# A change to a kernel

A Trainium2 kernel in raw Bass. Each change is traced through the code before it is run; then its result is given, and at the end why.

## The inputs

From the reference program:

~~~python
D_MODEL = 2048
BATCH = 1
SEQ = 256
DEPTH = 2
N_MIXERS = 4
EPS = 1e-6
SSM_D_INNER = 2 * D_MODEL
SSM_HEAD_DIM = 64
SSM_N_HEADS = SSM_D_INNER // SSM_HEAD_DIM
SSM_N_GROUPS = 8
SSM_HEADS_PER_GROUP = SSM_N_HEADS // SSM_N_GROUPS
SSM_D_STATE = 128
SSM_CONV = 4
SSM_CHUNK = 128
SSM_CONV_DIM = SSM_D_INNER + 2 * SSM_N_GROUPS * SSM_D_STATE
SSM_IN_DIM = SSM_D_INNER + SSM_CONV_DIM + SSM_N_HEADS
NSA_N_HEADS = 16
NSA_HEAD_DIM = D_MODEL // NSA_N_HEADS
NSA_KV_GROUPS = 4
NSA_HEADS_PER_GROUP = NSA_N_HEADS // NSA_KV_GROUPS
NSA_KV_DIM = NSA_KV_GROUPS * NSA_HEAD_DIM
NSA_CMP_STRIDE = 16
NSA_CMP_BLOCK = 2 * NSA_CMP_STRIDE
NSA_CMP_HIDDEN = 256
NSA_SEL_BLOCK = 64
NSA_TOP_N = 16
NSA_WINDOW = 512
NSA_Q_BLOCK = 32
NSA_IN_DIM = NSA_N_HEADS * NSA_HEAD_DIM + 6 * NSA_KV_DIM + 3 * NSA_N_HEADS
NSA_FORCE = 1e4
GDN_QK_HEADS = 16
GDN_V_HEADS = 32
GDN_HEAD_DIM = 128
GDN_KEY_DIM = GDN_QK_HEADS * GDN_HEAD_DIM
GDN_VAL_DIM = GDN_V_HEADS * GDN_HEAD_DIM
GDN_CONV = 4
~~~

The reference program's inputs, by name, type and shape:

~~~text
x: float32 [1, 256, 2048]
mix_norm: float32 [2, 2048]
ffn_norm: float32 [2, 2048]
ssm_w_in: float32 [1, 2048, 10304]
ssm_conv_w: float32 [1, 4, 6144]
ssm_conv_b: float32 [1, 6144]
ssm_dt_bias: float32 [1, 64]
ssm_a_log: float32 [1, 64]
ssm_d: float32 [1, 64]
ssm_norm: float32 [1, 4096]
ssm_w_out: float32 [1, 4096, 2048]
nsa_w_in: float32 [1, 2048, 5168]
nsa_q_norm: float32 [1, 128]
nsa_k_norm: float32 [1, 128]
nsa_cmp_pos: float32 [1, 32, 128]
nsa_cmp_k_w1: float32 [1, 4096, 256]
nsa_cmp_k_w2: float32 [1, 256, 128]
nsa_cmp_v_w1: float32 [1, 4096, 256]
nsa_cmp_v_w2: float32 [1, 256, 128]
nsa_w_out: float32 [1, 2048, 2048]
gdn_w_in: float32 [0, 2048, 12352]
gdn_conv_w: float32 [0, 4, 8192]
gdn_a_log: float32 [0, 32]
gdn_dt_bias: float32 [0, 32]
gdn_norm: float32 [0, 128]
gdn_w_out: float32 [0, 4096, 2048]
sgu_w_in: float32 [0, 2048, 8192]
sgu_norm: float32 [0, 4096]
sgu_w_s: float32 [0, 16, 128, 128]
sgu_b_s: float32 [0, 16, 128]
sgu_w_out: float32 [0, 4096, 2048]
ffn_w_gu: float32 [2, 2048, 11264]
ffn_conv_w: float32 [2, 3, 5632]
ffn_conv_b: float32 [2, 5632]
ffn_w_down: float32 [2, 5632, 2048]
~~~

## The kernel

This version passes the check below. Parts that the changes do not touch are left out, as marked.

~~~python
from contextlib import ExitStack
import numpy as np
import concourse.bass as bass
from concourse import mybir
P = 128
T = 256
L = 128
D_TILES = 2048 // P
RING = 4
UNIT = 8
WARM = 16
EPS = 1e-6
GROUPS = 8
GH = 8
HD = 64
XT_G = 4
HEADS = GROUPS * GH
S_TILES = XT_G * GROUPS
FFN_TILES = 5632 // P
KVG = 4
HPG = 4
NCMP = T // 16 - 1
CMP_L = 32
CMP_N = 2 * KVG * NCMP
KVS_ORDER = [0, 1, 2, 3, 8, 9, 10, 11, 4, 5, 6, 7, 12, 13, 14, 15]
CMP_GAPS = [3, 4, 5, 5, 6, 7, 8, 8, 9, 10, 11, 11, 12, 13, 14, 14]
FOLD_BANK = [2, 6]
NEG = -1e30
# ... lines 29 to 35 left out
CONST = {}
# ... lines 37 to 45 left out
    def __init__(self, before, blocks, tiles, dram, first_tile=0, per_body=2, banks=None, together=1, first_banks=None):
# ... lines 47 to 52 left out
        self.body = per_body * len(self.cuts)
# ... lines 54 to 70 left out
        self.order, at = [], 0
# ... lines 72 to 89 left out
def trunk(nc, x_in, consts_in, head_in, w_ssm_in, w_ssm_out, w_gu0, w_gu1, w_down0, w_down1, w_nsa_in,
          w_cmp, w_cmp2, w_nsa_out, out):
    ph = {}
    last = None
    for name, blocks, tiles, dram, *more in (
# ... lines 95 to 100 left out
        if name == "kvs":
            last = ph[name] = Woven(last, blocks, tiles, dram, [9 + m for m in KVS_ORDER], CMP_GAPS, w_cmp)
        else:
            last = ph[name] = Phase(last, blocks, tiles, dram, *more)
# ... lines 105 to 107 left out
    with ctx:
        def sb(name, shape, dt=F32, on=None):
            return (on or ctx).enter_context(nc.sbuf_tensor(name, shape, dt))
# ... lines 111 to 116 left out
        xn = sb("xn", [P, D_TILES, 2 * T], F32R)
        cst = sb("cst", [P, N_CONST])
        ones = sb("ones", [P, P])
        ident = sb("ident", [P, P])
# ... lines 121 to 154 left out
        with ExitStack() as st:
            with ExitStack() as st2:
                cin = [sb(f"cin{i}", [P, CMP_L * CMP_N], F32R, st2) for i in range(2)]
            o_nsa = sb("o_nsa", [P, D_TILES, 2 * T], F32R, st)
            kv = sb("kv", [P, 24, T], F32, st)
            q = sb("q", [P, D_TILES, T], F32, st)
            chid = sb("chid", [P, 4, KVG * NCMP], F32, st)
            w2 = sb("w2", [P, 4, P], F32, st)
# ... lines 163 to 176 stand in the diff
            nm = sb("nm", [P, HPG, 6], F32, st)
            den = sb("den", [P, HPG, 6], F32, st)
            cf = sb("cf", [P, HPG, 6], F32, st)
            cin_f = [q[:, 8 * i:8 * i + 8].rearrange("p a t -> p (a t)")[:, 0:CMP_L * KVG * NCMP].rearrange(
                "p (l g n) -> p l g n", l=CMP_L, g=KVG) for i in range(2)]
            ksq = [q[:, 2 * n:2 * n + 2].rearrange("p a t -> p (a t)") for n in range(4)]
            kcsq = q[:, 8, 0:KVG * NCMP]
            halves = [q[0:CMP_N, 9 + i] for i in range(2)]
# ... lines 185 to 195 stand in the diff
            if p.first_banks and isinstance(i, int) and i == 0:
                return ps[p.first_banks[k]]
# ... lines 198 to 214 left out
        xn_rounded, xn_ready = sem("xn_rounded"), sem("xn_ready")
# ... lines 216 to 235 left out
        kdiag_ready, kbc_done = sem("kdiag_ready"), sem("kbc_done")
        ksq_ready, kss_done, kstd_ready, krs_ready, k_ready = sem("ksq_ready"), sem("kss_done"), sem("kstd_ready"), sem("krs_ready"), sem("k_ready")
        kqn_ready, vt_done, vt_ready = sem("kqn_ready"), sem("vt_done"), sem("vt_ready")
        gexp_ready, gsig_step, gt_done, gt_ready = sem("gexp_ready"), sem("gsig_step"), sem("gt_done"), sem("gt_ready")
        qsq_ready, qss_done, qstd_ready, rq_step = sem("qsq_ready"), sem("qss_done"), sem("qstd_ready"), sem("rq_step")
        floor_set, mask_zero, mask_ready = sem("floor_set"), sem("mask_zero"), sem("mask_ready")
        cmp_masked, cmp_max = sem("cmp_masked"), sem("cmp_max")
        staged, scores_done, masked, nm_ready, exp_done = sem("staged"), sem("scores_done"), sem("masked"), sem("nm_ready"), sem("exp_done")
        den_step, cf_ready, probs_ready, turned_p, pt0_ready = sem("den_step"), sem("cf_ready"), sem("probs_ready"), sem("turned_p"), sem("pt0_ready")
        o_done, pt1_ready, o_rounded, o_ready = sem("o_done"), sem("pt1_ready"), sem("o_rounded"), sem("o_ready")
        def loop(eng, first, n, body):
# ... lines 247 to 250 left out
            elif n - first > 2:
# ... lines 252 to 260 left out
            n_scaled += ph[name].tiles
        XN_READY = [4, 4 + D_TILES, 4 + 2 * D_TILES, 4 + 3 * D_TILES]
# ... lines 263 to 269 stand in the diff
            body(0)
            body(1)
            with eng.Fori(2, KVG) as g:
                body(g)
            for v in range(8):
                attend(KVG - 1, v)
        block = ctx.enter_context(nc.Block())
        @block.sync
        def _(sp):
# ... lines 279 to 303 left out
            sp.wait_ge(out_stored, 16 * D_TILES)
        @block.scalar
        def _(act):
            act.dma_start(cst[:, 0:D_TILES], consts_in[:, 0:D_TILES]).then_inc(gains_landed, 16)
# ... lines 308 to 324 left out
            def stream_std(n):
                act.wait_ge(ssum_done, n + 1)
                act.activation(rstd[:], ps[2][:, 0:T], ACT.Sqrt, scale=1.0 / (D_TILES * P), bias=eps[:, 0:1]).then_inc(std_ready, 1)
            for c in range(4):
                act.wait_ge(x_landed[c], 16)
                act.activation(xsq[c][:], resid[:, 4 * c:4 * c + 4], ACT.Square).then_inc(xsq_ready, 1)
# ... lines 331 to 377 left out
            def scan_decay(g, half):
                act.wait_ge(cum_masked, g + 1)
                for h in DECAY_HEADS[half]:
                    for c in range(2):
                        last = act.activation(wcum[:, h, c], wcum[:, h, c], ACT.Exp, bias=tk[:, 2 + c, bass.ds(g * GH + h, 1)])
# ... lines 383 to 455 left out
            def ffn(l, p_gu, p_down):
                def body(j, nxt):
                    jj = j + l * FFN_TILES
                    gate_at = 2 if is_body(j, 0) else 1
                    for v in range(4):
# ... lines 461 to 465 left out
                        if v == gate_at + 1:
                            act.wait_ge(tile_out, p_gu.tile0 + 1 + 2 * j)
                            act.wait_ge(gate_act, jj)
                            act.activation(gcv[:], gpad[:, 2:2 + T], ACT.Identity,
                                           scale=cst[:, bass.ds(j * 3 + (CONST["ffn_conv_w"] + 3 * l * FFN_TILES + 2), 1)],
                                           bias=cst[:, bass.ds(j + (CONST["ffn_conv_b"] + l * FFN_TILES), 1)]).then_inc(gconv_begun, 1)
# ... lines 472 to 475 left out
                        if v == 3:
                            take_cross(p_gu, j, 1)
                            act.wait_ge(h_formed, jj + 1)
                            act.activation(hid[:, bass.ds(j, 1), 0:T], up[:].rearrange("p (o t) -> p o t", o=1), ACT.Copy).then_inc(hid_rounded, 1)
# ... lines 480 to 496 left out
            act.activation(gate[:], gate[:], ACT.Exp, scale=-1.0).then_inc(gexp_ready, 1)
            def cin_round(i):
                act.wait_ge(cin_formed, i + 1)
                act.activation(cin[i][:, 0:CMP_L * CMP_N].rearrange("p (l n) -> p l n", l=CMP_L)[:, :, 0:KVG * NCMP],
                               cin_f[i].rearrange("p l g n -> p l (g n)"), ACT.Copy).then_inc(cin_rounded, 1)
# ... lines 502 to 508 stand in the diff
            def cmp_copy(i):
                act.wait_ge(unit_used, p.unit0 + p.inner_at[8 * i + 7] + 1)
# ... lines 511 to 518 left out
                act.activation(kvt[:, g].rearrange("p a d -> p (a d)"), ps[2 + g][:], ACT.Copy).then_inc(vt_ready, 1)
            p = ph["kvs"]
            steps = {4: lambda: key_square(0), 5: lambda: key_square(1), 8: lambda: key_square(2), 9: lambda: key_square(3),
                     10: lambda: cmp_silu(0), 11: key_std}
            for v in range(p.body):
# ... lines 524 to 530 stand in the diff
                    if p.ends(0)[v] in steps:
                        steps[p.ends(0)[v]]()
                for i in range(2):
                    if v == p.inner_at[8 * i + 7]:
                        cmp_copy(i)
            def exps(G, h):
                u = h % 3
                act.wait_ge(nm_ready, G * HPG + (h + 1))
                for b in range(3):
                    for c in range(2):
                        rows = prc[:, u, c, 0:NCMP] if b == 0 else prs[u][:, b - 1, 0:L] if c == 0 else prs[u][:, b - 1, L:3 * L]
                        last = act.activation(rows, rows, ACT.Exp, scale=rq[:, c, h:h + 1],
                                              bias=nm[:, h, 2 * b + c:2 * b + c + 1], accum_out=den[:, h, 2 * b + c:2 * b + c + 1])
                last.then_inc(exp_done, 1)
            def pt0_copy(G, h):
                act.wait_ge(turned_p, G * HPG + (h + 1))
                act.activation(pts[h % 2][:, 0, 0:3 * L], ps[6][:, 0:3 * L], ACT.Copy)
                act.activation(pts[h % 2][0:NCMP, 0, 3 * L:4 * L], ps[6][0:NCMP, 3 * L:4 * L], ACT.Copy).then_inc(pt0_ready, 1)
            def o_round(G, h):
                act.wait_ge(o_done, G * HPG + (h + 1))
# ... lines 551 to 566 left out
            def q_body(g):
                p = ph["q"]
                for v in range(p.body):
# ... lines 570 to 580 left out
                    elif v == 2:
                        values_turned(3)
                        act.wait_ge(kcmp_done, 1)
                        act.activation(kcsq, ps[6][:, 0:KVG * NCMP], ACT.Square).then_inc(ksq_ready, 1)
                    elif v == 4:
                        act.wait_ge(kss_done, 2)
                        act.activation(krc[:], ps[6][:, P:P + KVG * NCMP], ACT.Sqrt, scale=1.0 / P,
                                       bias=eps[:, 0:1]).then_inc(kstd_ready, 1)
            def last_attend(G, v):
                attend(G, v)
                if v in LATE_UNITS:
                    round_unit(ph["nsa_out"].unit0 + RING + LATE_UNITS.index(v), UNIT)
            q_bodies(act, q_body, last_attend)
            out_tiles(ph["nsa_out"], 3)
# ... lines 595 to 601 stand in the diff
                acc = bank(p, i, k)
                before = p.bank_age
                if p.first_banks and is_body(i, 1):
                    pe.wait_ge(tile_out, p.tile0)
                elif cut == 0 and not (p.first_banks and is_body(i, 0)) and (not isinstance(i, int) or t + i * p.per_body >= before):
                    pe.wait_ge(tile_out, t - before + 1 + i * p.per_body)
# ... lines 608 to 613 stand in the diff
                mm.then_inc(unit_used, 1)
            def cmp_unit(p, v, u):
                i, slot = u // 8, (p.unit0 + v) % RING
# ... lines 617 to 621 left out
                for b in range(4):
# ... lines 623 to 626 left out
                    mm = pe.matmul(acc, rows, lo, start=False, stop=(l == CMP_L - 1))
                mm.then_inc(unit_used, 1)
            def cmp_fold(i):
# ... lines 630 to 633 left out
                for f in range(2):
                    mm = pe.matmul(ps[FOLD_BANK[i]][:, f * KVG * NCMP:(f + 1) * KVG * NCMP], halves[i][:, f * P:(f + 1) * P],
                                   fold[0:CMP_N], start=True, stop=True)
                mm.then_inc(cmp_folded, 1)
            def stream_norm(n):
                pe.wait_ge(ssq_step, D_TILES * n)
                pe.matmul(ps[2][:, 0:T], ones[:], ssq[:], start=True, stop=True).then_inc(ssum_done, 1)
            def gemm_first(n, p):
# ... lines 642 to 652 stand in the diff
                    for v in range(p.body):
                        gemm_unit(p, i, v, x, n)
                loop(pe, first, p.n, body)
# ... lines 656 to 658 left out
            for c in range(4):
                pe.wait_ge(xsq_ready, c + 1)
                for m in range(4):
                    mm = pe.matmul(ps[2][:, 0:T], ones[:], xsq[c][:, m], start=(c + m == 0), stop=(c + m == 6))
# ... lines 663 to 669 stand in the diff
                pe.wait_ge(wend_ready, 1)
                for a, src in enumerate((wcum[0:HEADS, 4, 0], wcum[0:HEADS, 4, 1], wcum[0:HEADS, 6, 0], wcum[0:HEADS, 6, 1],
                                         wcum[0:HEADS, 7, 0])):
                    mm = pe.transpose(ps[3][:, a * HEADS:(a + 1) * HEADS], src, ident[0:HEADS, 0:HEADS])
                mm.then_inc(tk_formed, 1)
            def scan_turn(g):
# ... lines 676 to 680 left out
                for c in range(2):
                    cut = slice(c * L, (c + 1) * L)
# ... lines 683 to 685 left out
                pe.transpose(ps[4][:, 2 * L:3 * L], bc[:, 0, 0:L], ident[:]).then_inc(turned, 1)
# ... lines 687 to 690 left out
            def scan_y(g):
# ... lines 692 to 694 left out
                for h in range(GH):
# ... lines 696 to 699 left out
                    mm = pe.matmul(y[:, L:T], xw[:, xh], cex[:, h], start=False, stop=True)
                mm.then_inc(y_done, 1)
# ... lines 702 to 728 left out
            def spacer(at, x):
                pe.matmul(ps[at][:, 0:T], ones[:], x, start=True, stop=True)
            def ffn(l, p_gu, p_down):
# ... lines 732 to 736 left out
                gemm(p_gu, xn, first=3)
                for v in range(p_down.body):
# ... lines 739 to 741 left out
                    gemm_unit(p_down, 0, v, hid)
                gemm(p_down, hid, first=1)
            ffn(0, ph["gu0"], ph["down0"])
            gemm_first(2, ph["kvc"])
            gemm(ph["kvc"], xn, first=1)
            gemm(ph["gates"], xn)
            def key_sums():
                pe.wait_ge(ksq_ready, 4)
                for a in range(4 * KVG):
# ... lines 751 to 757 stand in the diff
            def turn_values(g):
                pe.wait_ge(tile_out, ph["kvs"].tile0 + 12 + g + 1)
                pe.wait_ge(k_ready, g + 1)
                for a in range(4):
                    tile = (12, 20)[a // 2] + g
                    mm = pe.transpose(ps[2 + g][:, a * P:(a + 1) * P], kv[:, tile, (a % 2) * L:(a % 2 + 1) * L], ident[:])
                mm.then_inc(vt_done, 1)
            p = ph["kvs"]
            steps = {9: lambda: cmp_fold(0), 10: key_sums, 13: key_scales}
            for v in range(p.body):
                if p.order[v][0] is None:
                    cmp_unit(p, v, p.order[v][1])
                else:
                    gemm_unit(p, 0, v, xn)
# ... lines 772 to 775 left out
            def compressed():
                pe.wait_ge(w2_landed, 16)
                pe.wait_ge(chid_ready, 2)
                for m in range(2):
                    mm = pe.matmul(ps[6][:, 0:KVG * NCMP], w2[:, m], chid[:, m], start=(m == 0), stop=(m == 1))
                mm.then_inc(kcmp_done, 1)
                for g in range(KVG):
                    for m in range(2):
                        mm = pe.matmul(ps[7][0:NCMP, g * P:(g + 1) * P], chid[:, 2 + m, g * NCMP:(g + 1) * NCMP], w2[:, 2 + m],
# ... lines 785 to 796 stand in the diff
                for h in range(HPG):
                    for c in range(2):
                        a = c * HPG + h
                        mm = pe.matmul(ps[6][:, a:a + 1], qsq[:, h, c * L:(c + 1) * L], ones[:, 0:1], start=True, stop=True)
                mm.then_inc(qss_done, 1)
# ... lines 802 to 815 stand in the diff
                pe.wait_ge(probs_ready, G * HPG + (h + 1))
                pe.wait_ge(pt0_ready, G * HPG + h)
                pe.wait_ge(pt1_ready, G * HPG + h)
                for b in range(2):
                    for a in range(3):
                        pe.transpose(ps[6 + b][:, a * L:(a + 1) * L], prs[u][:, b, a * L:(a + 1) * L], ident[:])
                    mm = pe.transpose(ps[6 + b][0:NCMP, 3 * L:4 * L], prc[:, u, b, 0:NCMP], ident[:])
                mm.then_inc(turned_p, 1)
            def outputs(G, h):
                o, pth = ps[4 + h % 2], pts[h % 2]
# ... lines 826 to 828 left out
                if not isinstance(G, int) or G * HPG + h >= 2:
                    pe.wait_ge(o_ready, G * HPG + (h - 1))
# ... lines 831 to 839 stand in the diff
                if v < 4:
                    scores(G, v)
# ... lines 842 to 845 left out
            def q_body(g):
                if is_body(g, 1):
                    pe.wait_ge(k_ready, 5)
                for v in range(ph["q"].body):
                    gemm_unit(ph["q"], g, v, xn)
                    if not is_body(g, 0):
                        attend(g - 1, v)
                    elif v == 0:
                        turn_values(1)
                        turn_values(2)
                    elif v == 1:
                        turn_values(3)
                        compressed()
# ... lines 859 to 865 stand in the diff
                if v == 0:
                    pe.wait_ge(o_ready, UNIT)
                if v == EARLY_UNITS[2]:
                    pe.wait_ge(masked, D_TILES)
                if v in EARLY_UNITS:
                    gemm_unit(ph["nsa_out"], 0, EARLY_UNITS.index(v), o_nsa)
            q_bodies(pe, q_body, last_attend)
# ... lines 873 to 879 stand in the diff
        def _(dve):
            TT, TS, STT = dve.tensor_tensor, dve.tensor_scalar, dve.scalar_tensor_tensor
            def split_unit(c, n, i=0, step=0):
# ... lines 883 to 886 left out
                TT(w_lo[:, slot, 0:n * P], raw[:, slot, 0:n * P], w_hi[:, slot, 0:n * P].bitcast(F32), ALU.subtract).then_inc(unit_split, 1)
            def tile_sum(p, i, k, dst, n=T):
                dve.wait_ge(cross_copied, p.tile0 + k + 1 + i * p.per_body)
                summed = TT(dst, bank(p, i, k)[:, 0:n], cross[:, (p.tile0 + k) % 2, 0:n], ALU.add)
                if p.tile0 in SCALED:
                    summed.then_inc(raw_sum, 1)
                    dve.wait_ge(raw_sum, SCALED[p.tile0] + k + 1 + i * p.per_body)
                    TT(dst, dst, rstd[:] if len(dst.shape) == 2 else rstd[:].unsqueeze(1), ALU.mult).then_inc(tile_out, 1)
                else:
                    summed.then_inc(tile_out, 1)
            def stream_rstd(n):
                dve.wait_ge(std_ready, n + 1)
                dve.reciprocal(rstd[:], rstd[:]).then_inc(rstd_ready, 1)
# ... lines 900 to 903 left out
            def scaled(k):
                TT(xy[k][:], xg[k][:], rstd[:].unsqueeze(1).broadcast_to([P, 4, T]), ALU.mult).then_inc(xy_ready, 1)
            def rest(k):
                dve.wait_ge(xn_rounded, k + 1)
                TT(xn[:, 4 * k:4 * k + 4, T:2 * T], xy[k][:], xn[:, 4 * k:4 * k + 4, 0:T].bitcast(F32), ALU.subtract).then_inc(xn_ready, 1)
            dve.wait_ge(gains_landed, 16)
            for c in range(4):
                dve.wait_ge(x_landed[c], 16)
                for m in range(4):
                    last = TS(xg[c][:, m], resid[:, 4 * c + m], col("mix_norm", 4 * c + m), None, ALU.mult)
                last.then_inc(xg_ready, 1)
# ... lines 915 to 926 left out
            def dt_body(i, nxt):
# ... lines 928 to 931 left out
                STT(h[0], ps[0][0:HEADS, 0:T], hc[:, 0:1], cross[0:HEADS, 0], ALU.add, ALU.add).then_inc(tile_out, 1)
# ... lines 933 to 974 left out
            def scan_xdt(g):
# ... lines 976 to 978 left out
                for c in range(2):
                    last = TT(xdt[:, c].rearrange("p (h d) -> p h d", h=GH), ps[2 + c][:].rearrange("p (h d) -> p h d", h=GH), per_head(c, g), ALU.mult)
# ... lines 981 to 983 left out
            def scan_w(g):
                dve.wait_ge(decay_ready, 3 * g + 3)
                dve.wait_ge(sbt_ready, g + 1)
                for c in range(2):
                    last = TT(wcum[:, :, c], wcum[:, :, c], sbt[:, c * L:(c + 1) * L].unsqueeze(1).broadcast_to([P, GH, L]), ALU.mult)
                last.then_inc(w_ready, 1)
            def scan_yz(g):
                dve.wait_ge(y_done, g + 1)
                dve.wait_ge(xd_ready, g + 1)
                for b in range(2):
                    pair = yz[:, 2 * b:2 * b + 2].rearrange("p a t -> p (a t)")
                    last = TT(pair, ps[2 + b][:], pair, ALU.add)
# ... lines 996 to 999 left out
            def scan_norm(g):
# ... lines 1001 to 1003 left out
                for t in range(XT_G):
                    last = STT(yz[:, t], yz[:, t], cst[:, bass.ds(g * XT_G + (CONST["ssm_norm"] + t), 1)], grs[:], ALU.mult, ALU.mult)
# ... lines 1006 to 1047 left out
            def out_tiles(p, n):
                def body(i, nxt):
                    for v in range(p.body):
# ... lines 1051 to 1058 left out
                        if v in p.ends(i):
# ... lines 1060 to 1064 left out
                            TT(row, row, cross[:, t], ALU.add).then_inc(resid_step, 1)
                            dve.wait_ge(resid_step, RESID[p.tile0] + k + 1 + i * p.per_body)
                            TT(row, bank(p, i, k)[:, 0:T], row, ALU.add).then_inc(tile_out, 1)
# ... lines 1068 to 1071 left out
            def ffn(l, p_gu, p_down):
                dve.memset(gpad[:, 0:2], 0.0).then_inc(gpad_set, 1)
                dve.wait_ge(gpad_set, l + 1)
                def body(j, nxt):
                    jj = j + l * FFN_TILES
                    gate_at = 2 if is_body(j, 0) else 1
                    for v in range(4):
# ... lines 1079 to 1084 left out
                        if v == gate_at + 1:
                            dve.wait_ge(gconv_begun, jj + 1)
                            for a in (1, 0):
                                STT(gcv[:], gpad[:, a:a + T], cst[:, bass.ds(j * 3 + (CONST["ffn_conv_w"] + 3 * l * FFN_TILES + a), 1)],
                                    gcv[:], ALU.mult, ALU.add).then_inc(gtap, 1)
                                if a:
                                    dve.wait_ge(gtap, jj * 2 + 1)
                        if v == 3:
# ... lines 1093 to 1096 left out
                            TT(up[:], up[:], gact[:], ALU.mult).then_inc(h_formed, 1)
                            dve.wait_ge(hid_rounded, jj + 1)
                            row = hid[:, bass.ds(j, 1)].rearrange("p o t -> p (o t)")
                            TT(row[:, T:2 * T], up[:], row[:, 0:T].bitcast(F32), ALU.subtract).then_inc(hid_ready, 1)
# ... lines 1101 to 1104 left out
            def plain_tiles(p, dst):
                def body(i, nxt):
                    for v in range(p.body):
# ... lines 1108 to 1110 left out
                        if v in p.ends(i):
                            tile_sum(p, i, p.ends(i)[v], dst(i * p.per_body + p.ends(i)[v]))
                bodies(dve, p, body)
# ... lines 1114 to 1123 stand in the diff
                    a = CONST["pos"] + 16 * half
                    last = TT(cin_f[i][:, 16 * half:16 * half + 16, g],
                              kv[:, 4 * i + g].rearrange("p (n l) -> p l n", l=16)[:, :, half:half + NCMP],
                              cst[:, a:a + 16].unsqueeze(2).broadcast_to([P, 16, NCMP]), ALU.add)
                if g == KVG - 1:
                    last.then_inc(cin_formed, 1)
            def cin_rest(i):
                n = KVG * NCMP
                both = cin[i][:, 0:CMP_L * CMP_N].rearrange("p (l n) -> p l n", l=CMP_L)
                dve.wait_ge(cin_rounded, i + 1)
                TT(both[:, :, n:2 * n], cin_f[i].rearrange("p l g n -> p l (g n)"), both[:, :, 0:n].bitcast(F32), ALU.subtract).then_inc(cin_ready, 1)
# ... lines 1135 to 1168 stand in the diff
                dve.tensor_reduce(mx[:, h, 0:2], prc[:, u], AX.X, ALU.max).then_inc(cmp_max, 1)
                dve.wait_ge(cmp_max, G * HPG + (h + 1))
                dve.wait_ge(masked, G * HPG + (h + 1))
                if h == 0:
                    dve.wait_ge(qstd_ready, G + 1)
                    dve.reciprocal(rq[:], rq[:]).then_inc(rq_step, 1)
                dve.wait_ge(rq_step, G + 1)
                STT(nm[:, h].rearrange("p (b c) -> p b c", b=3), mx[:, h].rearrange("p (b c) -> p b c", b=3), -1.0,
                    rq[:, :, h:h + 1].rearrange("p c o -> p o c").broadcast_to([P, 3, 2]), ALU.mult, ALU.mult).then_inc(nm_ready, 1)
            def normalise(G, h):
# ... lines 1179 to 1181 left out
                TS(den[:, h], den[:, h], 1e-30, None, ALU.max).then_inc(den_step, 1)
                dve.wait_ge(den_step, H * 2 + 1)
                dve.reciprocal(den[:, h], den[:, h]).then_inc(den_step, 1)
                dve.wait_ge(den_step, H * 2 + 2)
                TT(cf[:, h].rearrange("p (b c) -> p b c", b=3), den[:, h].rearrange("p (b c) -> p b c", b=3),
                   gate_t[:].rearrange("p c (b h) -> p b c h", b=3)[:, :, :, bass.ds(H, 1)].rearrange("p b c o -> p b (c o)"),
                   ALU.mult).then_inc(cf_ready, 1)
# ... lines 1189 to 1191 left out
                for c, cut in enumerate((slice(0, L), slice(L, 3 * L))):
                    rows = prs[u][:, :, cut]
                    last = TT(rows, rows, by_c[:, 1:3, c:c + 1].broadcast_to([P, 2, (c + 1) * L]), ALU.mult)
                last.then_inc(probs_ready, 1)
            def pt1_copy(G, h):
                dve.wait_ge(turned_p, G * HPG + (h + 1))
                dve.tensor_copy(pts[h % 2][:, 1, 0:3 * L], ps[7][:, 0:3 * L])
                dve.tensor_copy(pts[h % 2][0:NCMP, 1, 3 * L:4 * L], ps[7][0:NCMP, 3 * L:4 * L]).then_inc(pt1_ready, 1)
            def o_rest(G, h):
                dve.wait_ge(o_rounded, G * HPG + (h + 1))
                row = o_nsa[:, bass.ds(G * HPG + h, 1)].rearrange("p o t -> p (o t)")
                TT(row[:, T:2 * T], ps[4 + h % 2][:, 0:T], row[:, 0:T].bitcast(F32), ALU.subtract).then_inc(o_ready, 1)
# ... lines 1204 to 1214 left out
            def q_body(g):
                p = ph["q"]
                for v in range(p.body):
                    split_unit(p.unit0 + RING + v, UNIT, g, p.body)
                    if v % 2:
# ... lines 1220 to 1223 left out
                        tile_sum(p, g, v // 2, q_st[:, v // 2])
                    if not is_body(g, 0):
                        attend(g - 1, v)
                    elif v == 3:
                        dve.wait_ge(vcmp_done, 1)
                        dve.tensor_copy(vcn[:].rearrange("p g d -> p (g d)"), ps[7][0:NCMP, :]).then_inc(vcmp_out, 1)
                    elif v == 5:
# ... lines 1231 to 1240 stand in the diff
                        dve.wait_ge(floor_set, 1)
            def last_attend(G, v):
                attend(G, v)
                if v in LATE_UNITS:
                    split_unit(ph["nsa_out"].unit0 + RING + LATE_UNITS.index(v), UNIT)
# ... lines 1246 to 1249 left out
        def _(pool):
            pool.memset(ones[:], 1.0).then_inc(ones_set, 1)
            pool.memset(ident[:], 0.0).then_inc(ident_zero, 1)
            pool.wait_ge(ident_zero, 1)
            pool.affine_select(out=ident[:], in_=ident[:], compare_op=ALU.not_equal, fill=1.0, base=0, pattern=[[-1, P]],
                               channel_multiplier=1).then_inc(ident_set, 1)
            def stream_squares(n, p):
                def ready(m):
                    pool.wait_ge(tile_out, p.tile0 + 1 + m)
                def add(m):
                    ready(m)
                    row = resid[:, bass.ds(m, 1)].rearrange("p o t -> p (o t)")
                    pool.wait_ge(ssq_step, D_TILES * (n - 1) + m)
                    pool.tensor_tensor(psq[:], row, row, ALU.mult).then_inc(sq_formed, 1)
                    pool.wait_ge(sq_formed, (D_TILES - 1) * (n - 1) + m)
                    pool.tensor_tensor(ssq[:], ssq[:], psq[:], ALU.add).then_inc(ssq_step, 1)
                ready(0)
                pool.tensor_tensor(ssq[:], resid[:, 0], resid[:, 0], ALU.mult).then_inc(ssq_step, 1)
# ... lines 1268 to 1273 left out
            def sum_squares(g):
                pool.wait_ge(ysq_ready, g + 1)
                pool.tensor_tensor(xdt[:, 0], xdt[:, 0], xdt[:, 1], ALU.add).then_inc(sq_half, 1)
                pool.wait_ge(sq_half, g + 1)
                pool.tensor_tensor(xdt[:, 0, 0:T], xdt[:, 0, 0:T], xdt[:, 0, T:2 * T], ALU.add).then_inc(sq_summed, 1)
            def scan(g):
                pool.wait_ge(y_done, g)
                pool.dma_start(wcum[:].rearrange("p h c l -> p h (c l)"), cum_dram[bass.ds(g * GH, GH), :].partition_broadcast(P)).then_inc(cum_landed, 16)
                pool.dma_start(cex[:], cum_dram[bass.ds(g * GH, GH), L:T].partition_broadcast(P)).then_inc(cum_landed, 16)
# ... lines 1283 to 1287 left out
                pool.tensor_tensor(yz[:], xf[:], cst[:, bass.ds(g * XT_G + CONST["ssm_d"], XT_G)].unsqueeze(2).broadcast_to([P, XT_G, T]),
                                   ALU.mult).then_inc(xd_ready, 1)
# ... lines 1290 to 1295 left out
                pool.tensor_tensor(cex[:], cex[:], bc[:, 1, L:T].unsqueeze(1).broadcast_to([P, GH, L]), ALU.mult).then_inc(cex_ready, 1)
# ... lines 1297 to 1300 left out
            pool.memset(msk[:], 0.0).then_inc(mask_zero, 1)
            pool.memset(mskc[:], 0.0).then_inc(mask_zero, 1)
            pool.wait_ge(mask_zero, 2)
            for a in (0, 2 * L):
                pool.affine_select(out=msk[:, a:a + L], in_=msk[:, a:a + L], compare_op=ALU.is_ge, fill=NEG, base=0,
                                   pattern=[[-1, L]], channel_multiplier=1)
            pool.affine_select(out=mskc[:], in_=mskc[:], compare_op=ALU.is_ge, fill=NEG, base=-(CMP_L - 1),
                               pattern=[[L, 2], [-16, NCMP]], channel_multiplier=1).then_inc(mask_ready, 1)
            pool.memset(fold[:], 0.0).then_inc(fold_zero, 1)
            pool.wait_ge(fold_zero, 1)
            pool.affine_select(out=fold[:], in_=fold[:], compare_op=ALU.not_equal, fill=1.0, base=0, pattern=[[-1, KVG * NCMP]],
                               channel_multiplier=1).then_inc(fold_half, 1)
# ... lines 1313 to 1321 stand in the diff
                pool.tensor_copy(v_st, kvt[:, bass.ds(G, 1)].rearrange("p o a d -> p (o a d)"))
                pool.tensor_copy(vcs[:], vcn[:, bass.ds(G, 1)].rearrange("p o d -> p (o d)")).then_inc(staged, 1)
            def query_squares(g):
                for h in range(HPG):
                    pool.wait_ge(tile_out, ph["q"].tile0 + (h + 1) + g * HPG)
                    pool.wait_ge(qss_done, g)
                    pool.tensor_tensor(qsq[:, h], q_st[:, h], q_st[:, h], ALU.mult).then_inc(qsq_ready, 1)
# ... lines 1329 to 1333 left out
            with pool.Fori(2, KVG) as g:
# ... lines 1335 to 1397 left out
~~~

## The check

Each version is built for the chip and then run in the instruction-level simulator with its race detector on. The run must end, and the outputs must be finite and agree with the reference within bounds. A version can fail by a data race, a semaphore race, a deadlock, NaN or inf, wrong values, a read of memory that it has not written, or a refusal by the build. The simulator fills memory that was never written with NaN and refuses most reads of bytes that still belong to an earlier tile.

## Change 1, to the kernel above

~~~diff
--- before.py
+++ after.py
@@ -163,14 +163,13 @@
             kvt = sb("kvt", [P, KVG, 4, P], F32, st)
             gate = sb("gate", [P, T], F32, st)
             gate_t = sb("gate_t", [P, 2, 48], F32, st)
-            kcn = sb("kcn", [P, KVG * NCMP], F32, st)
+            kc = sb("kc", [P, KVG, NCMP + T], F32, st)
             vcn = sb("vcn", [NCMP, KVG, P], F32, st)
             vcs = sb("vcs", [NCMP, P], F32, st)
             rq = sb("rq", [P, 2, HPG], F32, st)
             kqn = sb("kqn", [P, 1], F32, st)
             pr2 = sb("pr2", [P, 2, 2, 3 * L], F32, st)
             prc = sb("prc", [P, 3, 2, NCMP + 1], F32, st)
-            pt = sb("pt", [P, 2, 4 * L], F32, st)
             msk = sb("msk", [P, 3 * L], F32, st)
             mskc = sb("mskc", [P, 2, NCMP], F32, st)
             mx = sb("mx", [P, HPG, 6], F32, st)
@@ -185,11 +184,11 @@
             fold = sb("fold", [P, KVG * NCMP], F32, st)
             krs = sb("krs", [P, 4 * KVG], F32, st)
             kdiag = q[:, 0:8].rearrange("p a t -> p (a t)").rearrange("p (n k) -> p n k", k=L)
-            keys = [kv[:, a:a + 2].rearrange("p a t -> p (a t)") for a in (8, 10, 16, 18)]
+            keys = [kc[:, 0:2, NCMP:], kc[:, 2:4, NCMP:], kv[:, 16:18], kv[:, 18:20]]
             krc = sb("krc", [P, KVG * NCMP], F32, st)
             q_st, qsq = q[:, 0:HPG], q[:, HPG:2 * HPG]
             prs = [pr2[:, 0], pr2[:, 1], q[:, 13:16].rearrange("p a t -> p (a t)").rearrange("p (b n) -> p b n", b=2)]
-            pts = [pt[:], q[:, 9:13].rearrange("p (b a) t -> p b (a t)", b=2)]
+            pts = [kv[:, 8:12].rearrange("p (b a) t -> p b (a t)", b=2), q[:, 9:13].rearrange("p (b a) t -> p b (a t)", b=2)]
             v_st = kv[:, 6:8].rearrange("p a t -> p (a t)")
         ps = [ctx.enter_context(nc.psum_tensor(f"ps{i}", [P, 2 * T], F32)) for i in range(8)]
         def bank(p, i, k):
@@ -263,7 +262,7 @@
         def norm_weight(n, m):
             at = CONST["ffn_norm" if n % 2 else "mix_norm"] + n // 2 * D_TILES
             return cst[:, bass.ds(m + at, 1)]
-        EARLY_UNITS, LATE_UNITS = [0, 1, 4, 5], [2, 3, 6, 7]
+        EARLY_UNITS, LATE_UNITS = [0, 1, 4, 7], [4, 5, 6, 7]
         def is_body(i, n):
             return isinstance(i, int) and i == n
         def q_bodies(eng, body, attend):
@@ -502,7 +501,7 @@
             def key_square(n):
                 act.wait_ge(cin_ready, 2)
                 act.wait_ge(tile_out, ph["kvs"].tile0 + 2 * n + 2)
-                act.activation(ksq[n], keys[n], ACT.Square).then_inc(ksq_ready, 1)
+                act.activation(ksq[n].rearrange("p (a t) -> p a t", a=2), keys[n], ACT.Square).then_inc(ksq_ready, 1)
             def key_std():
                 act.wait_ge(kss_done, 1)
                 act.activation(krs[:], ps[6][:, 0:4 * KVG], ACT.Sqrt, scale=1.0 / P, bias=eps[:, 0:1]).then_inc(kstd_ready, 1)
@@ -524,7 +523,7 @@
                 round_unit(p.unit0 + RING + v, UNIT)
                 if v == 3:
                     cin_round(0)
-                if v == 5:
+                if v == 7:
                     cin_round(1)
                 if v in p.ends(0):
                     take_cross(p, 0, p.ends(0)[v])
@@ -595,7 +594,7 @@
             ffn(1, ph["gu1"], ph["down1"])
         @block.tensor
         def _(pe):
-            def gemm_unit(p, i, v, x, n=T):
+            def gemm_unit(p, i, v, x, n=T, quarters=False):
                 k, cut = p.plan(i)[v]
                 k0, slot = sum(p.cuts[:cut]), (p.unit0 + v) % RING
                 t = p.tile0 + k
@@ -608,6 +607,8 @@
                 slots = [(k0 + b, slice(b * P, (b + 1) * P)) for b in range(p.sizes[v])]
                 pe.wait_ge(unit_split, p.unit0 + v + 1 + i * p.body)
                 for kb, cols in slots:
+                    if quarters and kb % 4 == 0:
+                        pe.wait_ge(xn_ready, kb // 4 + 1)
                     pe.matmul(acc[:, n:2 * n], w_lo[:, slot, cols], x[:, kb, 0:n], start=(kb == 0), stop=False, skip_group_check=True)
                     mm = pe.matmul(acc[:, 0:2 * n], w_hi[:, slot, cols], x[:, kb, 0:2 * n], start=False, stop=(kb == p.blocks - 1),
                                    skip_group_check=True)
@@ -642,11 +643,11 @@
                 second = [c for k, c in p.plan(0)].index(1)
                 for v in range(p.body):
                     if v == 0:
-                        pe.wait_ge(xn_ready, 2 if n == 0 else XN_READY[n] - D_TILES // 2)
+                        pe.wait_ge(xn_ready, XN_READY[n] - D_TILES // 2)
                     if v == second:
                         pe.wait_ge(xn_ready, XN_READY[n])
                     gemm_unit(p, 0, v, xn)
-                    if v == second and n:
+                    if v == second:
                         stream_norm(n)
             def gemm(p, x, first=0, n=T):
                 def body(i):
@@ -663,7 +664,8 @@
             mm.then_inc(ssum_done, 1)
             for m in range(2 * WARM):
                 pe.matmul(ps[3][:, 0:P], ones[:], ones[:], start=True, stop=True)
-            gemm_first(0, ph["dt"])
+            for v in range(ph["dt"].body):
+                gemm_unit(ph["dt"], 0, v, xn, quarters=True)
             pe.wait_ge(ident_set, 1)
             def turn_dt():
                 pe.wait_ge(ncum_ready, 1)
@@ -751,7 +753,7 @@
                     mm = pe.matmul(ps[6][:, a:a + 1], ksq[a // 4][:, (a % 4) * L:(a % 4 + 1) * L], ones[:, 0:1], start=True, stop=True)
                 mm.then_inc(kss_done, 1)
             def key_scales():
-                pe.wait_ge(kdiag_ready, 1)
+                pe.wait_ge(kdiag_ready, 2)
                 pe.wait_ge(chid_ready, 1)
                 for n in range(4):
                     pe.matmul(ps[2 + n][:], ones[:], kdiag[:, 4 * n:4 * n + 4], start=True, stop=True).then_inc(kbc_done, 1)
@@ -785,12 +787,12 @@
                                        start=(m == 0), stop=(m == 1))
                 mm.then_inc(vcmp_done, 1)
             def turn_gates():
-                pe.wait_ge(gsig_step, 2)
+                pe.wait_ge(gexp_ready, 1)
                 pe.wait_ge(vcmp_out, 1)
                 for c in range(2):
                     mm = pe.transpose(ps[7][:, c * 48:(c + 1) * 48], gate[0:48, c * L:(c + 1) * L], ident[0:48, 0:48])
                 mm.then_inc(gt_done, 1)
-            kvf = kv[:].rearrange("p a t -> p (a t)")
+            kvf, kcf = kv[:].rearrange("p a t -> p (a t)"), kc[:].rearrange("p g n -> p (g n)")
             def query_sums(G):
                 pe.wait_ge(qsq_ready, HPG * (G + 1))
                 pe.wait_ge(pt0_ready, HPG * G)
@@ -802,14 +804,11 @@
             def scores(G, h):
                 pe.wait_ge(masked, G * HPG + h)
                 pe.wait_ge(tile_out, ph["q"].tile0 + (h + 1) + G * HPG)
-                for b in range(2):
-                    s = ps[2 + b]
-                    key0 = (G + (8 + 8 * b)) * T
-                    pe.matmul(s[:, 0:L], q_st[:, h, 0:L], kvf[:, bass.ds(key0, L)], start=True, stop=True)
-                    pe.matmul(s[:, L:3 * L], q_st[:, h, L:T], kvf[:, bass.ds(key0, T)], start=True, stop=True)
-                for c in range(2):
-                    mm = pe.matmul(ps[2][:, 3 * L + c * NCMP:3 * L + (c + 1) * NCMP], q_st[:, h, c * L:(c + 1) * L],
-                                   kcn[:, bass.ds(G * NCMP, NCMP)], start=True, stop=True)
+                n = NCMP + L
+                pe.matmul(ps[2][:, 0:n], q_st[:, h, 0:L], kcf[:, bass.ds(G * (NCMP + T), n)], start=True, stop=True)
+                pe.matmul(ps[2][:, n:n + NCMP + T], q_st[:, h, L:T], kcf[:, bass.ds(G * (NCMP + T), NCMP + T)], start=True, stop=True)
+                pe.matmul(ps[3][:, 0:L], q_st[:, h, 0:L], kvf[:, bass.ds((G + 16) * T, L)], start=True, stop=True)
+                mm = pe.matmul(ps[3][:, L:3 * L], q_st[:, h, L:T], kvf[:, bass.ds((G + 16) * T, T)], start=True, stop=True)
                 mm.then_inc(scores_done, 1)
             def turn_probs(G, h):
                 u = h % 3
@@ -831,9 +830,8 @@
                 for b in range(2):
                     pe.matmul(o[:, 0:T], v_st[:, 2 * b * P:(2 * b + 1) * P], pth[:, b, 0:T], start=(b == 0), stop=False)
                     pe.matmul(o[:, L:T], v_st[:, (2 * b + 1) * P:(2 * b + 2) * P], pth[:, b, T:3 * L], start=False, stop=False)
-                for c in range(2):
-                    mm = pe.matmul(o[:, c * L:(c + 1) * L], vcs[:], pth[0:NCMP, c, 3 * L:4 * L], start=False, stop=(c == 1))
-                mm.then_inc(o_done, 1)
+                pe.matmul(o[:, 0:T].rearrange("p (c l) -> p c l", c=2), vcs[:], pth[0:NCMP, :, 3 * L:4 * L], start=False,
+                          stop=True).then_inc(o_done, 1)
             def attend(G, v):
                 if 3 <= v <= 6:
                     turn_probs(G, v - 3)
@@ -859,7 +857,7 @@
                     elif v == 3:
                         pe.wait_ge(ksq_ready, 5)
                         pe.matmul(ps[6][:, P:P + KVG * NCMP], ones[:], kcsq, start=True, stop=True).then_inc(kss_done, 1)
-                    elif v == 4:
+                    elif v == 5:
                         turn_gates()
             def last_attend(G, v):
                 attend(G, v)
@@ -873,7 +871,7 @@
             pe.wait_ge(o_ready, D_TILES)
             for v in range(RING, ph["nsa_out"].body):
                 gemm_unit(ph["nsa_out"], 0, v, o_nsa)
-            spacer(4, kv[:, 8])
+            spacer(4, kv[:, 16])
             gemm(ph["nsa_out"], o_nsa, first=1)
             ffn(1, ph["gu1"], ph["down1"])
         @block.vector
@@ -1114,10 +1112,6 @@
             plain_tiles(ph["kvc"], lambda m: kv[:, bass.ds(m, 1)].rearrange("p o t -> p (o t)"))
             plain_tiles(ph["gates"], lambda m: gate[:])
             TT(kqn[:], col("k_norm"), col("q_norm"), ALU.mult).then_inc(kqn_ready, 1)
-            dve.wait_ge(gexp_ready, 1)
-            TS(gate[:], gate[:], 1.0, None, ALU.add).then_inc(gsig_step, 1)
-            dve.wait_ge(gsig_step, 1)
-            dve.reciprocal(gate[:], gate[:]).then_inc(gsig_step, 1)
             def cin_form(i, g):
                 dve.wait_ge(tile_out, ph["kvc"].tile0 + 8)
                 for half in range(2):
@@ -1135,34 +1129,42 @@
             def norm_keys(n):
                 dve.wait_ge(kqn_ready, 1)
                 dve.wait_ge(kbc_done, n + 1)
-                STT(keys[n], keys[n], kqn[:], ps[2 + n][:], ALU.mult, ALU.mult).then_inc(k_ready, 1)
+                STT(keys[n], keys[n], kqn[:], ps[2 + n][:].rearrange("p (a t) -> p a t", a=2), ALU.mult, ALU.mult).then_inc(k_ready, 1)
             def key_roots():
                 dve.wait_ge(kstd_ready, 1)
                 dve.reciprocal(krs[:], krs[:]).then_inc(krs_ready, 1)
+                dve.wait_ge(krs_ready, 1)
+            def key_diagonals(half):
+                a = slice(2 * KVG * half, 2 * KVG * (half + 1))
+                TT(kdiag[:, a], ident[:].unsqueeze(1).broadcast_to([P, 2 * KVG, L]), krs[:, a].unsqueeze(2).broadcast_to([P, 2 * KVG, L]),
+                   ALU.mult).then_inc(kdiag_ready, 1)
             p = ph["kvs"]
             for v in range(p.body):
                 split_unit(p.unit0 + RING + v, UNIT)
                 if v in p.ends(0):
                     k = p.ends(0)[v]
-                    tile_sum(p, 0, k, kv[:, 8 + KVS_ORDER[k]])
+                    tile_sum(p, 0, k, kc[:, KVS_ORDER[k], NCMP:] if KVS_ORDER[k] < KVG else kv[:, 8 + KVS_ORDER[k]])
                     if k == 11:
                         key_roots()
+                        key_diagonals(0)
+                    if k == 12:
+                        key_diagonals(1)
                     if k in (13, 14):
                         norm_keys(2 * k - 26)
                         norm_keys(2 * k - 25)
-                if v < 4:
-                    cin_form(v // 2, 2 * (v % 2))
-                    cin_form(v // 2, 2 * (v % 2) + 1)
-                if v in (4, 6):
-                    cin_rest(v // 2 - 2)
+                if v < 8:
+                    cin_form(v // 4, v % 4)
+                if v in (4, 8):
+                    cin_rest(v // 4 - 1)
             def mask(G, h):
                 u = h % 3
                 dve.wait_ge(scores_done, G * HPG + (h + 1))
                 dve.wait_ge(turned_p, G * HPG + h // 3)
-                TT(prc[:, u, :, 0:NCMP], ps[2][:, 3 * L:3 * L + 2 * NCMP].rearrange("p (c n) -> p c n", c=2), mskc[:], ALU.add).then_inc(cmp_masked, 1)
+                TT(prc[:, u, :, 0:NCMP], ps[2][:, 0:2 * (NCMP + L)].rearrange("p (c n) -> p c n", c=2)[:, :, 0:NCMP], mskc[:], ALU.add).then_inc(cmp_masked, 1)
                 for b in range(2):
                     for c, cut in enumerate((slice(0, L), slice(L, 3 * L))):
-                        last = dve.tensor_tensor_reduce(prs[u][:, b, cut], ps[2 + b][:, cut], msk[:, cut], 1.0, NEG,
+                        at = cut.start + (0 if b else (c + 1) * NCMP)
+                        last = dve.tensor_tensor_reduce(prs[u][:, b, cut], ps[2 + b][:, at:at + (c + 1) * L], msk[:, cut], 1.0, NEG,
                                                         ALU.add, ALU.max, mx[:, h, 2 * b + 2 + c:2 * b + 3 + c])
                 last.then_inc(masked, 1)
                 dve.wait_ge(cmp_masked, G * HPG + (h + 1))
@@ -1231,10 +1233,13 @@
                         dve.wait_ge(kstd_ready, 2)
                         dve.reciprocal(krc[:], krc[:]).then_inc(krs_ready, 1)
                         dve.wait_ge(krs_ready, 2)
-                        STT(kcn[:], ps[6][:, 0:KVG * NCMP], kqn[:], krc[:], ALU.mult, ALU.mult).then_inc(k_ready, 1)
+                        by_group = [a.rearrange("p (g n) -> p g n", g=KVG) for a in (ps[6][:, 0:KVG * NCMP], krc[:])]
+                        STT(kc[:, :, 0:NCMP], by_group[0], kqn[:], by_group[1], ALU.mult, ALU.mult).then_inc(k_ready, 1)
                     elif v == 6:
                         dve.wait_ge(gt_done, 1)
-                        dve.tensor_copy(gate_t[:].rearrange("p c h -> p (c h)"), ps[7][:, 0:96]).then_inc(gt_ready, 1)
+                        TS(gate_t[:].rearrange("p c h -> p (c h)"), ps[7][:, 0:96], 1.0, None, ALU.add).then_inc(gsig_step, 1)
+                        dve.wait_ge(gsig_step, 1)
+                        dve.reciprocal(gate_t[:], gate_t[:]).then_inc(gt_ready, 1)
                         dve.wait_ge(mask_ready, 1)
                         dve.wait_ge(gt_ready, 1)
                         dve.memset(prc[:], FLOOR).then_inc(floor_set, 1)
@@ -1313,9 +1318,6 @@
             pool.wait_ge(fold_half, 1)
             pool.affine_select(out=fold[:], in_=fold[:], compare_op=ALU.not_equal, fill=1.0, base=-KVG * NCMP, pattern=[[-1, KVG * NCMP]],
                                channel_multiplier=1).then_inc(fold_set, 1)
-            pool.wait_ge(krs_ready, 1)
-            pool.tensor_tensor(kdiag, ident[:].unsqueeze(1).broadcast_to([P, 4 * KVG, L]),
-                               krs[:].unsqueeze(2).broadcast_to([P, 4 * KVG, L]), ALU.mult).then_inc(kdiag_ready, 1)
             pool.wait_ge(kbc_done, 4)
             def stage(G):
                 pool.wait_ge(o_done, G * HPG)
~~~

### Trace

1. The diff, in order.
 - Buffers: `kcn` (60 floats) and `pt` (2 x 512 floats) go, and `kc` [P, 4, 271] comes. `keys[0:2]` move to `kc[..., NCMP:]`, and `pts[0]` moves to `kv[:, 8:12]`.
 - `EARLY_UNITS` becomes [0,1,4,7] and `LATE_UNITS` [4,5,6,7].
 - ACT: `ksq[n]` is viewed as two rows, and `cin_round(1)` moves from v 5 to v 7.
 - PE: `gemm_unit` gains `quarters`, `gemm_first` loses its n == 0 cases, and dt is issued directly. `key_scales` waits for `kdiag_ready` 2, and `turn_gates` waits for `gexp_ready` and moves to v 5. `scores` is repacked into banks 2 and 3, the compressed matmuls in `outputs` are merged, and the spacer reads `kv[:, 16]`.
 - DVE: the sigmoid tail moves after the transpose, and `norm_keys` gets 3-D views. `key_diagonals` takes Pool's multiply. `cin_form` is spread over v 0 to 7, and `cin_rest` goes to v 4 and 8. `mask` gets new offsets, and the compressed keys go into `kc`.
 - Pool: the `krs_ready` wait and the kdiag multiply go.

2. Space. `kc` takes 4 x 271 x 4 = 4336 bytes per partition. `kcn` frees 240 and `pt` frees 4096, also 4336. Growth is zero.

3. Who writes `kc`? `tile_sum` writes `kc[:, KVS_ORDER[k], NCMP:]` for k 0 to 3, each [P, 256]. The `len(dst.shape) == 2` branch fits that shape. The STT at v 5 of q_body(0) writes columns 0:15 of all four groups and raises `k_ready` to 5. PE waits for `k_ready` 5 in body 1, before the first `scores`. Every byte is written by then.

4. `pts[0]` in `kv[:, 8:12]`: does a live value remain there? kvc writes tiles 0 to 7. KVS_ORDER 0 to 3 now lands in `kc`, and orders 4 to 15 land in kv 12 to 23. `turn_values` reads 12+g and 20+g, the keys read 16 to 19, and the spacer moved to 16. Tiles 8 to 11 belong to `pts[0]` alone in the printed code.

5. Score columns. n = 143. Bank 2 holds chunk 0 in 0:143 and chunk 1 in 143:414, inside 512. `mask` reads the compressed part at 0:15 and 143:158, from the (c n) view with n = 143. For b = 0 the start is 0+15 = 15, giving 15:143, and then 128+30 = 158, giving 158:414. For b = 1 it is 0:128 and 128:384 in bank 3. All match. The second start=True in bank 2 clears bits, which the Trainium skill's PSUM page says leaves the data alone. Nothing accumulates there.

6. `outputs`: the merged matmul reads `pth[0:NCMP, :, 3L:4L]`, [15, 2, 128], and writes 256 contiguous columns. Their bits were set by the start matmul over 0:T. It adds onto both halves, as the two matmuls did.

7. dt: `quarters` waits for `xn_ready` 1, 2, 3, 4 at kb 0, 4, 8, 12. `rest(k)` raises it once per four blocks, after `xn_rounded`. Each read is covered.

8. Gates: PE transposes exp(-x) after `gexp_ready`. DVE adds 1 and takes the reciprocal, with a `gsig_step` wait between. The order is kept, and so is the sigmoid.

9. Removed Pool waits: `kdiag` now comes from DVE after `krs_ready` 1, through `kstd_ready` and `kss_done`, so PE has finished reading ksq. `key_scales` waits for both halves, at k 11 and 12, before its step at tile 13.

10. Now `cin_form` against `cin_round`. DVE runs `cin_form(v // 4, v % 4)`, and `cin_formed` rises when g == 3: at v = 3 and at v = 7. The old code called two groups per step, so it rose at v = 1 and v = 3, while ACT waited at v = 3 and 5. That left two steps of lead. The new code has none. Does something in the same step depend the other way?

11. ACT at v = 3 runs `round_unit`, then `cin_round(0)`, which does `act.wait_ge(cin_formed, i + 1)`, value 1. Only afterwards comes `if v in p.ends(0): take_cross(...)`. DVE at v = 3 runs `split_unit`, then `if v in p.ends(0): tile_sum(...)`, and only afterwards `cin_form(0, 3)`. `tile_sum` opens with `dve.wait_ge(cross_copied, p.tile0 + k + 1 + ...)`. The copy into `cross` is ACT's `take_cross`, whose body is not printed.

12. Is v = 3 a tile's end? The constructor of `Woven` is left out, so the printed facts are used. A tile has D_TILES = 16 blocks and kvs units take UNIT = 8, hence two units per tile. The first CMP_GAPS entry is 3, so on the natural reading no compressed unit stands among the first six or so. With the tiles in turn, units 0,1 are tile 0 and units 2,3 are tile 1. Tile 1 therefore ends at v = 3. Pairing two tiles' cuts would also end a tile at v = 3.

13. Values at that point. DVE has done groups 0, 1 and 2 at v 0, 1 and 2, and `cin_formed` is 0. Tile 0 ended at v = 1 and passed, since ACT waits for no `cin_formed` there. At v = 3 ACT has rounded its unit, so DVE's split passes. ACT then stands at `cin_formed` >= 1. DVE stands in `tile_sum` with k = 1 at `cross_copied` >= tile0 + 2, which ACT would raise only after its stand. Group 3 is formed after that line. The two wait on each other.

14. Can another engine break the circle? `cin_formed` has its one increment in `cin_form` on DVE, and the cross copy sits in ACT's own program behind the wait. Each queue is in order, so neither passes its wait. The same circle would arise at v = 7 with `cin_formed` 2 if unit 7 ends tile 3.

15. Remaining places. `LATE_UNITS`: ring units 4 to 7 reuse the slots of early units 0 to 3. PE issues those at v 0, 1, 4 and 7, and the refills are prepared at v 4, 5, 6 and 7. At v = 7 the refill needs PE's v = 7 unit, which follows `attend`. Its inner waits are partly left out, so that place stays open, later than step 13.

16. The layout changes hold up. The retimed compression input does not: ACT needs group 3 in step 3 before it copies the cross half, and DVE needs that copy before it forms group 3. This is certain on every schedule once tile 1 ends at v = 3, and it comes early in kvs, before any attention step. The forecast is a deadlock, with the unseen unit order of `Woven` as the remaining doubt.

Verdict before the run: it deadlocks (chance of passing: 10 in 100).

### Result

The version deadlocked.

~~~text
DeadlockException: Deadlock detected!
simulate(): machine quiescent with 19 timeline(s) still parked — deadlock:
  core 0 I-12466: parked on SemWait { wait: SyncWait { sync_type: semaphore, id: 107, ant_name: Some("cross_copied"), wait_mode: sem_ge_imm, wait_value: Some(212), wait_reg: None }, receive_overhead_ns: 7 }
  core 0 I-13994: parked on SemWait { wait: SyncWait { sync_type: semaphore, id: 193, ant_name: Some("kbc_done"), wait_mode: sem_ge_imm, wait_value: Some(4), wait_reg: None }, receive_overhead_ns: 8 }
  core 0 I-3074: parked on SemWait { wait: SyncWait { sync_type: semaphore, id: 179, ant_name: Some("cin_formed"), wait_mode: sem_ge_imm, wait_value: Some(1), wait_reg: None }, receive_overhead_ns: 8 }
[cut]
~~~

## Trying a fix

Step 13 found it: `cin_formed` 1 is ACT's wait in `cin_round(0)`, and `cross_copied` 212 is DVE's in `tile_sum`. `kbc_done` 4 is Pool, waiting behind them. The message is cut. Both rounds must follow their step's `take_cross`, including `cin_round(1)` at v = 7.

~~~diff
--- before.py
+++ after.py
@@ -522,12 +522,10 @@
             for v in range(p.body):
                 round_unit(p.unit0 + RING + v, UNIT)
-                if v == 3:
-                    cin_round(0)
-                if v == 7:
-                    cin_round(1)
                 if v in p.ends(0):
                     take_cross(p, 0, p.ends(0)[v])
                     if p.ends(0)[v] in steps:
                         steps[p.ends(0)[v]]()
+                if v in (3, 7):
+                    cin_round(v // 4)
                 for i in range(2):
                     if v == p.inner_at[8 * i + 7]:
~~~

ACT now copies the cross half before it waits for `cin_formed`, so DVE can leave `tile_sum` and form group 3. `cin_rest` at v = 4 and 8 still follows the rounds at v = 3 and 7. The first key square comes with tile 4, after v = 7, so its `cin_ready` wait cannot block a round. No count or space changes. The remaining risk is a fault in the later attention or early output units, which the run never reached. Chance of passing: 83 in 100.

The patched version passed the check.

The pass confirms that the fault was ACT's round standing ahead of its copy in the step to which the change had moved group 3. The patch cures it, though it was not run on a chip: the waits are kept, and only the round's place behind that step's copy changes. "Both rounds must follow" is too strong: `cin_form` ahead of `tile_sum` on DVE would also break the circle. That tile 3 ends at v = 7 is a guess at left-out lines, and that half was not tested alone.

## Why change 1 failed

The rule comes from the code and the message: a wait blocks what follows it in that engine's program, so an increment that stands behind another engine's blocked copy cannot free it. In the passing kernel `cin_formed` reached 1 at v = 1 and 2 at v = 3, two steps ahead of ACT's waits at 3 and 5. A chip running these waits would hang too (not run).

The trace in hindsight. The forecast of the trace was right, and steps 10 to 13 decided it. Step 12 rested on the left-out constructor of `Woven`; the result bears out a tile's end at v = 3: ACT parks there and has made the copies of the steps before, and DVE parks on a copy before it has run `cin_form(0, 3)`. Step 11 took the unprinted body of `take_cross` as the copy into `cross`, which the parked pair fits. Step 14's circle at v = 7 was never reached; the patched version moves that round behind its step's copy as well. Step 15's open doubt about `LATE_UNITS` is settled for the check: the patched version leaves those lines as they are and passes.

To carry over. When a producer is moved to later steps of a loop that two engines share, compare, in the step where producer and waiter now meet, the order of each engine's waits and increments; a consumer's wait ahead of work that the producer's engine needs first is a cycle.
